# Two-layer modulated convolution and pooling mixer with product-key weight retrieval

A Trainium2 kernel in raw Bass, and a series of changes to it. Each change is traced through the code, then its result is given.

SP streams weight tiles into the four slots of `raw`; ACT copies each into `high`, DVE writes the remainder into `low`, and PE multiplies `high` with `mov_h` and `mov_l`, and `low` with `mov_h`, into PSUM banks. `raw_full`, `high_ready`, `low_ready` and `product` count tiles, so each engine waits for the count that makes a slot full or free. Beside this stream DVE accumulates the modulation blocks of `w_mod` into `macc`, partly through the double-buffered `mtile`, PE sums them over the partitions, and DVE adds the bias into `mod`. Layer 0 mixes tokens with a gated convolution and layer 1 with windowed pooling, each followed by a residual update of `X`. A retrieval stage with up and down products then adds to `X` again, and semaphores alone order the five queues.

## The inputs

The reference program's inputs, by name, type and shape:

~~~text
x: float32 [1, 256, 1024]
c: float32 [1, 1024]
norm1_g: float32 [2, 1024]
norm2_g: float32 [2, 1024]
w_mod: float32 [2, 1024, 6144]
b_mod: float32 [2, 6144]
conv_w_in: float32 [1, 1024, 3072]
conv_w: float32 [1, 3, 1024]
conv_w_out: float32 [1, 1024, 1024]
pool_w_in: float32 [1, 1024, 1024]
pool_w_grp: float32 [1, 4, 256, 256]
pool_scale: float32 [1, 1024]
pool_w_out: float32 [1, 1024, 1024]
peer_w_q: float32 [2, 1024, 2048]
peer_k1: float32 [2, 128, 128]
peer_k2: float32 [2, 128, 128]
peer_u: float32 [2, 16384, 1024]
peer_v: float32 [2, 16384, 1024]
final_g: float32 [1024]
~~~

## The kernel

This version passes the check below. Parts that the changes do not touch are left out, as marked.

~~~python
from contextlib import ExitStack
import concourse.bass as bass
from concourse import mybir
F32 = mybir.dt.float32
F32R = mybir.dt.float32r
BF16 = mybir.dt.bfloat16
U32 = mybir.dt.uint32
ALU = mybir.AluOpType
ACT = mybir.ActivationFunctionType
AX_X = mybir.AxisListType.X
P = 128
D = 1024
DC = D // P
T = 256
TC = T // P
LAYERS = 2
NEXT = 5
MODS = 6
HEADS = 8
KEYS = 128
TOPK = 16
HALF = KEYS // 2
EPS = 1e-6
RING = 4
AHEAD = 3
WINDOWS = (16, 8, 4, 2)
PAD = max(WINDOWS)
TAPS = 3
SET = 8
SETS = P // SET
PAIRS = SET // 2
TURN = 76
FIRST_SET = 80
BANKS = 4
FOLDS = BANKS + KEYS - FIRST_SET
PARTS = 3
CHUNK = 1024
CHUNKS = KEYS * P // CHUNK
WRING = 4
WTILES = 2
GROUPS = KEYS // WTILES
LOWEST = -3.0e38
C_C, C_N1, C_N2 = 0, 8, 24
C_BM = 40
C_CW = C_BM + LAYERS * MODS * DC
C_PS = C_CW + TAPS * DC
C_FG = C_PS + DC
C_IOTA = C_FG + DC
C_EYE = C_IOTA + P
C_CNT = C_EYE + P
SMALL = C_CNT + len(WINDOWS) * PAD
HEAD = [(m, k) for m in (1, 0) for k in range(DC)]
RAW_K = (1, 3, 5)
STREAM = [[("conv_in", 24), ("conv_out", 8), ("query", 16), ("up", KEYS), ("down", KEYS)],
          [("pool_in", 8), ("pool_group", 4), ("pool_out", 8), ("query", 16), ("up", KEYS), ("down", KEYS)]]
def places():
    at, n = {}, 0
    for layer, runs in enumerate(STREAM):
        for name, tiles in runs:
            at[layer, name] = n
            n += tiles
    return at, n
class Steps:
    def __init__(self, eng, sem):
        self.eng, self.sem, self.n = eng, sem, 0
    def did(self, ins):
        ins.then_inc(self.sem, 1)
        self.n += 1
        return self.n
    def need(self, value):
        self.eng.wait_ge(self.sem, value)
    def link(self, ins):
        self.need(self.did(ins))
def program(nc, small, x_in, k_t, w_mod, conv_in, conv_out, query, up, down, pool_in, pool_group, pool_out,
            x_spill, out):
    AT, TILES = places()
# ... lines 77 to 81 left out
    with ExitStack() as ctx:
        def sb(name, shape, dt):
            return ctx.enter_context(nc.sbuf_tensor(name, shape, dt))
        def sem(name):
            return ctx.enter_context(nc.semaphore(name))
        A = sb("acts", [P, KEYS * T], F32)
# ... lines 88 to 109 left out
        table = [nc.dram_tensor(f"table{n}", (P * KEYS * P, 1), F32, kind="Internal").ap() for n in range(LAYERS)]
# ... lines 111 to 116 left out
        def part(a, n):
            return A[:, a:a + n]
        X = part(0, DC * T).rearrange("p (c t) -> p c t", c=DC)
# ... lines 120 to 136 left out
        Z = part(B0 + 2560, DC * T).rearrange("p (c t) -> p c t", c=DC)
        UP = part(B0 + 4864, DC * (PAD + T)).rearrange("p (c t) -> p c t", c=DC)
        W1 = part(B0 + 7168, 2 * (PAD + T)).rearrange("p (c t) -> p c t", c=2)
        W2 = part(B0 + 7936, 2 * (PAD + T)).rearrange("p (c t) -> p c t", c=2)
        WS = part(B0 + 8704, 2 * PAD).rearrange("p (c t) -> p c t", c=2)
        ROWS = TC * HEADS
        E = part(B0, TC * D).rearrange("p (tc n) -> p tc n", tc=TC)
        B1 = TURN * T
        Q = part(B1, 2 * HEADS * T).rearrange("p (n t) -> p n t", n=2 * HEADS)
        S = part(B1 + 4096, ROWS * 2 * KEYS)
        EQ = part(B1 + 8192, 2 * 2 * TOPK * TOPK)
        o = B1 + 9216
        SC = part(o, T)
        FL = part(o + 256, T).bitcast(U32)
        IDX = part(o + 512, 2 * T).bitcast(U32)
        AB = part(o + 1024, 4 * TOPK).bitcast(U32)
        EX = part(o + 1088, 2 * T)
        GT1 = part(o + 1600, P)
        PLACE = part(o + 1600 + P, TOPK)
        SUM = part(o + 1856, ROWS)
        RS = part(o + 1872, ROWS)
# ... lines 158 to 164 left out
        def psum(name, n):
            return ctx.enter_context(nc.psum_tensor(name, [P, n, 512], F32))
# ... lines 167 to 218 left out
        GROUP = range(AT[1, "pool_group"], AT[1, "pool_group"] + 4)
        def tile_row(s):
            return raw[:, s]
        def taken_of(n, v):
            return v[:, 0:D // 2] if isinstance(n, int) and n in GROUP else v
        def flat(t):
            return t[:].rearrange("p a b -> p (a b)")
        def side(m):
            return acc[:, m % 4] if m % 4 < 2 else ps[:, m % 4 - 2]
        def turned_back(c):
            b = (ps, acc)[c // 4]
            return b[:, c % 4 // 2, (c % 2) * T:(c % 2 + 1) * T]
        block = ctx.enter_context(nc.Block())
        @block.sync
        def _(sp):
            sp.sem_inc(mtile_used, 2)
            sp.sem_inc(next_used, NEXT)
            sp.dma_start(sm[:], small).then_inc(small_in, 16)
            def load(layer, name, j, s):
                n0 = AT[layer, name]
                static = isinstance(j, int)
                if not static or n0 + j >= RING:
                    sp.wait_ge(low_ready, j + (n0 - RING + 1))
                src = tiles_of[name, layer]
                src = src[j] if static else src[bass.ds(j, 1)].rearrange("a p n -> (a p) n")
                sp.dma_start(tile_row(s), src).then_inc(raw_full[s], 16)
            def load_mod(layer, m, k, t, slot):
                sp.wait_ge(mtile_used, t + 1)
                sp.dma_start(mtile[:, slot], w_mod[layer, k * P:(k + 1) * P, m * D:(m + 1) * D]
                             ).then_inc(mtile_in[slot], 16)
            for n, (m, k) in enumerate(HEAD):
                if n == 2:
# ... lines 251 to 271 left out
            def run(layer, name, tiles, first=0):
                with sp.Fori(0, tiles // RING) as i:
                    for s in range(RING):
                        load(layer, name, i * RING + (first + s), s)
            def clear(layer, at):
                cols = bass.ds(at, CHUNK) if not isinstance(at, int) else slice(at, at + CHUNK)
                sp.dma_start(rows[layer][:, cols], nothing).then_inc(zeroed[layer], 16)
            sp.wait_ge(const_ready, 5)
            for layer in range(LAYERS):
                if layer == 1:
                    run(1, "pool_in", 8)
                    for q in range(4):
                        sp.wait_ge(low_ready, GROUP[q] - RING + 1)
                        sp.dma_start(raw[:, q, 0:D // 2], pool_group[q][:, 0:D // 2]).then_inc(raw_full[q], 16)
                    run(1, "pool_out", 8)
# ... lines 287 to 335 left out
        def _(pool):
# ... lines 337 to 351 left out
            def fetch(layer, i, s, free):
                if free is not None:
                    pool.wait_ge(weighed, free)
                n = WTILES * P
                at = i * (WRING * n) + s * n
                cols = bass.ds(at, n) if not isinstance(at, int) else slice(at, at + n)
                nc.gpsimd.dma_start(wt[s], rows[layer][:, cols]).then_inc(wt_in[s], 16)
            for layer in range(LAYERS):
# ... lines 360 to 363 left out
                for s in range(WRING):
                    if s == 1:
                        pool.wait_ge(product, AT[layer, "down"] + RING)
                    fetch(layer, 0, s, layer * GROUPS - WRING + s + 1 if layer else None)
                with pool.Fori(0, GROUPS // WRING - 1) as i:
# ... lines 369 to 371 left out
        def _(act):
            act.sem_inc(evac_act, 2)
            act.sem_inc(evac_dve, 2)
            def round_tile(n, s):
                act.wait_ge(product, n + 1)
                nc.scalar.activation(taken_of(n, flat(high[s])), taken_of(n, tile_row(s)), ACT.Copy
                                     ).then_inc(high_ready, 1)
            def arrived(k, s):
                act.wait_ge(raw_full[s], k * 16)
            def ahead(i, n0, s):
                t = s + AHEAD
                arrived(i + (n0 // RING + t // RING + 1), t % RING)
                round_tile(i * RING + (n0 + t), t % RING)
            def second_half(i, n, bank_, to):
                act.wait_ge(product, i * RING + (n + 1 + RING))
                nc.scalar.activation(to, bank_[:, T:2 * T], ACT.Copy).then_inc(half_out, 1)
            def load_table(func):
                warm_count[0] += 1
                nc.scalar.activation(warm[:], eps[:], func).then_inc(warmed, 1)
                act.wait_ge(warmed, warm_count[0])
            warm_count = [0]
            def square(c):
                nc.scalar.activation(sq[:, c], X[:, c], ACT.Square).then_inc(sq_done, 1)
            def norm(k):
                if k == 0:
                    act.wait_ge(x_in_s, 16)
                    for c in range(DC):
                        square(c)
                elif k % 2:
                    act.dma_start(x_spill, flat2(X)).then_inc(spilled, 16)
                act.wait_ge(stat_done, k + 1)
                nc.scalar.activation(sd, gp[:, 0, 0:TC], ACT.Sqrt, bias=eps[:, 0:1],
                                     scale=1.0 / D).then_inc(sd_done, 1)
                if k == 4:
                    return
                def first_tile(n):
                    arrived(1, n)
                    nc.scalar.activation(flat(high[n]), tile_row(n), ACT.Copy).then_inc(high_ready, 1)
                if k == 0:
                    first_tile(0)
                shift = mod[:, (3 * (k % 2)) * DC:(3 * (k % 2) + 1) * DC]
                act.wait_ge(mod_taken, 6 if k == 0 else 4 * (2, 4, 6, 6)[k])
                for c in range(DC):
                    if k == 0 and c == DC // 2:
                        first_tile(1)
                        act.wait_ge(mod_taken, 8)
                    act.wait_ge(xr_done, DC * k + c + 1)
                    nc.scalar.activation(mov_h[:, c], xr[:, c], ACT.Identity,
                                         bias=shift[:, c:c + 1]).then_inc(mh_done, 1)
                if k == 0:
                    first_tile(2)
            def flat2(v):
                return v.rearrange("p c t -> p (c t)")
            def split_z(free, ready):
                for c in range(DC):
                    act.wait_ge(*free(c))
                    act.wait_ge(*ready(c))
                    nc.scalar.activation(mov_h[:, c], Z[:, c], ACT.Copy).then_inc(mh_done, 1)
            def only_round(n0, tiles):
                with act.Fori(0, tiles // RING) as i:
                    for s in range(RING):
                        ahead(i, n0, s)
            def conv_in_rounds(n0):
                for t in range(3 * DC - 1):
                    ahead(t // RING, n0, t % RING)
                    if t % 3 == 0:
                        act.wait_ge(evac_dve, 2 + t)
                        act.wait_ge(product, n0 + t + 1 + RING)
                        nc.scalar.activation(cs[:, t // 3 % 2], ps[:, t % 2, 0:T], ACT.Copy).then_inc(evac_dve, 1)
                split_z(lambda c: (freed, c + 1), lambda c: (evac_dve, 2 + 3 * (c + 1)))
                ahead((3 * DC - 1) // RING, n0, (3 * DC - 1) % RING)
            def round_and_square(n0, evac0):
                for c in range(DC + 1):
                    if c < DC:
                        ahead(c // RING, n0, c % RING)
                    if c:
                        act.wait_ge(evac_dve, 2 + evac0 + c)
                        nc.scalar.activation(sq[:, c - 1], X[:, c - 1], ACT.Square).then_inc(sq_done, 1)
            act.dma_start(keys, k_t[0]).then_inc(keys_in, 16)
            act.wait_ge(small_in, 16)
            nc.scalar.activation(ctmp[:], sm[:, C_C:C_C + DC], ACT.Exp, scale=-1.0).then_inc(cexp, 1)
            act.wait_ge(const_ready, 2)
            load_table(ACT.Sqrt)
            for layer in range(LAYERS):
# ... lines 456 to 460 left out
                else:
                    n0 = AT[1, "pool_in"]
                    for j in range(8):
                        ahead(j // RING, n0, j % RING)
                        act.wait_ge(product, n0 + j + 1 + RING)
                        nc.scalar.activation(UP[:, j, PAD:PAD + T], ps[:, j % 2, 0:T], ACT.Copy).then_inc(evac_dve, 1)
                    split_z(lambda c: (product, AT[1, "pool_group"] + RING), lambda c: (z_ready, c + 1))
                    n0 = AT[1, "pool_group"]
                    for j in range(4):
                        ahead(0, n0, j)
                        act.wait_ge(product, n0 + j + 1 + RING)
                        for c in range(2 * j, 2 * j + 2):
                            nc.scalar.activation(mov_h[:, c], side(j)[:, (c % 2) * T:(c % 2 + 1) * T], ACT.Copy,
                                                 scale=sm[:, C_PS + c:C_PS + c + 1]).then_inc(mh_done, 1)
                    round_and_square(AT[1, "pool_out"], 44)
                norm(norm_k + 1)
# ... lines 477 to 494 left out
                def gelu(i, first, s):
                    ahead(i, n0 + first, s)
                    act.wait_ge(product, i * RING + (n0 + first + s + 1 + RING))
                    nc.scalar.activation(A[:, bass.ds(i * (RING * T) + (first + s) * T, T)],
                                         ps[:, s % 2, 0:T], ACT.Gelu).then_inc(evac_act, 1)
                def gelus(first, trips):
                    with act.Fori(0, trips) as i:
                        for s in range(RING):
                            gelu(i, first, s)
# ... lines 504 to 521 left out
                def place(i, s):
                    return A[:, bass.ds(i * (RING * T) + (FIRST_SET + s) * T, T)]
                def gelu_sum(i, s):
                    act.wait_ge(folded, i * RING + (k0 + s + 1))
                    nc.scalar.activation(place(i, s), place(i, s), ACT.Gelu).then_inc(evac_act, 1)
# ... lines 527 to 535 left out
                def last_gelu(j):
                    act.wait_ge(folded, k0 + j - FIRST_SET + 1)
                    h = A[:, j * T:(j + 1) * T]
                    nc.scalar.activation(h, h, ACT.Gelu).then_inc(evac_act, 1)
                def weight(g, s, group):
                    act.wait_ge(weighed, group + (layer * GROUPS + 1))
                    nc.scalar.activation(mov_h[:, s], A[:, bass.ds(g * T, T)] if not isinstance(g, int)
                                         else A[:, g * T:(g + 1) * T], ACT.Copy).then_inc(wh_ready, 1)
                for j in range(KEYS - RING, KEYS):
                    if j == KEYS - 1:
# ... lines 546 to 578 left out
                def evac(b):
                    act.wait_ge(acc_done, 3 * layer + b + 1)
                    nc.scalar.activation(E[:, b % 2, (b // 2) * 512:(b // 2 + 1) * 512], acc[:, b, :], ACT.Copy
                                         ).then_inc(acc_out_act, 1)
                def squares(c0):
                    for c in range(c0, c0 + DC // 2):
                        act.wait_ge(x_ready, layer * DC + c + 1)
                        square(c)
# ... lines 587 to 597 left out
        def _(dve):
            steps = Steps(dve, step)
            did, need, link = steps.did, steps.need, steps.link
            def turn(v, n):
                return v.rearrange("p (r n) -> p r n", n=n)
            def rest_of(n):
                if n < TILES:
                    dve.wait_ge(high_ready, n + 1)
                    w = taken_of(n, flat(high[n % RING])).bitcast(F32)
                    nc.vector.tensor_tensor(taken_of(n, flat(low[n % RING])), taken_of(n, tile_row(n % RING)),
                                            w, ALU.subtract).then_inc(low_ready, 1)
            def slot(n):
                rest_of(n + AHEAD)
            dve.wait_ge(cexp, 1)
            link(nc.vector.tensor_scalar(ctmp[:], ctmp[:], 1.0, None, ALU.add))
            link(nc.vector.reciprocal(ctmp[:], ctmp[:]))
            link(nc.vector.tensor_tensor(cact[:], ctmp[:], sm[:, C_C:C_C + DC], ALU.mult))
            link(nc.vector.tensor_tensor(own, eye, sm[:, C_IOTA:C_IOTA + KEYS], ALU.mult))
            link(nc.vector.tensor_reduce(tok[:], own, AX_X, ALU.add))
            link(nc.vector.tensor_copy(twice, sm[:, C_IOTA:C_IOTA + KEYS].unsqueeze(2).broadcast_to([P, KEYS, 2])))
            link(nc.vector.tensor_copy(iota, twice))
            link(nc.vector.tensor_reduce(same32[:, 0:32], eye.rearrange("p (r i) -> p i r", i=32), AX_X, ALU.add))
            nc.vector.tensor_copy(same32[:, 32:P].rearrange("p (r i) -> p r i", i=32),
                                  same32[:, 0:32].unsqueeze(1).broadcast_to([P, 3, 32])).then_inc(same_ready, 1)
            def add_mod(m, tile, k, first):
                c = cact[:, k:k + 1]
                if first:
                    return nc.vector.tensor_scalar(macc[:, m], tile, c, None, ALU.mult)
                return nc.vector.scalar_tensor_tensor(macc[:, m], tile, c, macc[:, m], ALU.mult, ALU.add)
            def head_block(m, k, n0=0, n1=D):
                dve.wait_ge(mhead_in[HEAD.index((m, k))], 16)
                v, c, to = mhead[:, m, k, n0:n1], cact[:, k:k + 1], macc[:, m, n0:n1]
                if k == 0:
                    return nc.vector.tensor_scalar(to, v, c, None, ALU.mult)
                return nc.vector.scalar_tensor_tensor(to, v, c, to, ALU.mult, ALU.add)
            def finish_shift(c0, c1):
                dve.wait_ge(shift_half, c0 // (DC // 2) + 1)
                nc.vector.tensor_tensor(mod[:, c0:c1], acc[:, c0 // (DC // 2), c0:c1], sm[:, C_BM + c0:C_BM + c1],
                                        ALU.add).then_inc(mod_taken, 2)
            sums = [0]
            def finish_mod(layer, m0, m1):
                sums[0] += 1
                dve.wait_ge(msum_done, sums[0] - (sums[0] > 2))
                a, b = m0 * DC, m1 * DC
                bm = C_BM + layer * MODS * DC
                if sums[0] <= 2:
                    nc.vector.tensor_tensor(mod[:, a:b], gp[:, 1, a:b], sm[:, bm + a:bm + b],
                                            ALU.add).then_inc(mod_taken, 4)
                else:
                    for r in range(4):
                        q = slice(32 * r, 32 * r + 32)
                        got = gp[q, 1, 4 * a:4 * b].rearrange("p (n four) -> p n four", four=4)[:, :, r]
                        nc.vector.tensor_tensor(mod[q, a:b], got, sm[q, bm + a:bm + b], ALU.add
                                                ).then_inc(mod_taken, 1)
                dve.wait_ge(mod_taken, 4 * sums[0])
            def quarters(m):
                nc.vector.tensor_reduce(msum[:, m], macc[:, m].rearrange("p (j i) -> p j i", i=32), AX_X, ALU.add,
                                        apply_transpose=True).then_inc(quarters_done, 1)
            def norm(k):
# ... lines 657 to 682 left out
                def scaled(c):
                    dst = xr[:, c] if k < 4 else A[:, B0 + c * T:B0 + (c + 1) * T]
                    nc.vector.scalar_tensor_tensor(dst, X[:, c], weight[:, c:c + 1], gp[:, 0, T:2 * T], ALU.mult,
                                                   ALU.mult).then_inc(xr_done, 1)
                def rest(c):
                    moved[0] += 1
                    dve.wait_ge(mh_done, moved[0])
                    nc.vector.scalar_tensor_tensor(mov_l[:, c], xr[:, c], shift[:, c:c + 1],
                                                   mov_h[:, c].bitcast(F32), ALU.add,
                                                   ALU.subtract).then_inc(ml_done, 1)
                if k == 0:
# ... lines 694 to 707 left out
                    rest_of(0)
                    dve.wait_ge(mod_taken, 8)
                    for c in range(DC):
                        rest(c)
# ... lines 712 to 723 left out
            moved = [0]
            def split_z(c0=0, c1=DC):
                for c in range(c0, c1):
                    moved[0] += 1
                    dve.wait_ge(mh_done, moved[0])
                    nc.vector.tensor_tensor(mov_l[:, c], Z[:, c], mov_h[:, c].bitcast(F32),
                                            ALU.subtract).then_inc(ml_done, 1)
            def bank(n0, j):
                slot(n0 + j)
                dve.wait_ge(product, n0 + j + 1 + RING)
                return ps[:, j % 2, 0:T]
            def use_mtile(m, k, t, slot_):
                dve.wait_ge(mtile_in[slot_], t)
                add_mod(m, mtile[:, slot_], k, False).then_inc(mtile_used, 1)
            def shift2(c):
                dve.wait_ge(shift2_in[c % 2], (c // 2 + 1) * 16)
                if c:
                    dve.wait_ge(shift2_used, c)
                add_mod(3, mhead[:, 1, c], c, c == 0).then_inc(shift2_used, 1)
            def residual(n0, layer):
                t0 = layer * (DC - 2)
                def add_squares(c):
                    if c >= 2:
                        dve.wait_ge(total_done, t0 + c - 1)
                    dve.wait_ge(sq_done, (2 * layer + 1) * DC + c + 1)
                    nc.vector.tensor_tensor(total, sq[:, 0] if c == 1 else total, sq[:, c],
                                            ALU.add).then_inc(total_done, 1)
                for c in range(DC):
                    if layer or c:
                        slot(n0 + c)
                    if layer == 0 and 0 < c < DC - 1:
                        shift2(c)
                    if c >= 2:
                        add_squares(c - 1)
                    if layer == 0 and c == 0:
                        finish_mod(0, 2, 3)
                    if layer == 0 and c == 1:
                        dve.wait_ge(mtile_used, 2 + 2 * DC)
                        quarters(4)
                    dve.wait_ge(product, n0 + c + 1 + RING)
                    nc.vector.scalar_tensor_tensor(X[:, c], ps[:, c % 2, 0:T], mod[:, 2 * DC + c:2 * DC + c + 1],
                                                   X[:, c], ALU.mult, ALU.add).then_inc(evac_dve, 1)
                    if layer == 0 and c == 0:
                        slot(n0)
                        use_mtile(4, DC - 1, DC * 16, 1)
                if layer == 0:
                    shift2(DC - 1)
                    dve.wait_ge(shift2_used, DC)
                    quarters(3)
            def retrieval(layer, n0):
                tile = [0]
                def beside():
                    slot(n0 + tile[0])
                    tile[0] += 1
                def four(p):
                    return [(r, side, S[:, (2 * p + r) * 2 * KEYS + side * KEYS:][:, 0:KEYS])
                            for r in range(2) for side in range(2)]
                def index(p, r, side):
                    a = ((2 * p + r) * 2 + side) * TOPK
                    return IDX[:, a:a + TOPK]
                def best(p, r):
                    a = (2 * p + r) * TOPK
                    return SC[:, a:a + TOPK], FL[:, a:a + TOPK]
# ... lines 787 to 931 left out
                def over(v, n):
                    v = v[:, k * SET:(k + 1) * SET].rearrange("p (h two) -> p h two", two=2)
                    return v.unsqueeze(2).broadcast_to([P, PAIRS, n, 2])
                def number(a, b):
                    return iota[:, a:b].unsqueeze(1).broadcast_to([P, PAIRS, b - a, 2])
# ... lines 937 to 946 left out
            def weigh(layer, half, k):
                u = k % 2
                dve.wait_ge(scattered, (2 * layer + half) * SETS + k + 1)
                a = A[:, half * B0:half * B0 + HALF * T].rearrange("p (g t) -> p g t", t=T)
                a = a[:, :, P + k * SET:P + (k + 1) * SET]
                g = gp[:, u, :].rearrange("p (t g) -> p g t", t=SET)
                nc.vector.tensor_tensor(a, a, g, ALU.mult).then_inc(weighted, 1)
            def weigh_first(layer, q):
                dve.wait_ge(wt_in[q % WRING], 16 * (layer * (GROUPS // WRING) + q // WRING + 1))
                a = A[:, WTILES * q * T:WTILES * (q + 1) * T].rearrange("p (g t) -> p g t", t=T)[:, :, 0:P]
                nc.vector.tensor_tensor(a, a, wt[q % WRING].rearrange("p (g t) -> p g t", t=P),
                                        ALU.mult).then_inc(weighed, 1)
            halves = [0]
            def fold(bank_, at):
                halves[0] += 1
                dve.wait_ge(half_out, halves[0])
                return nc.vector.tensor_tensor(A[:, at:at + T], bank_[:, 0:T], A[:, at:at + T], ALU.add)
            def two_sets(half, k):
                for n in range(2):
                    weigh(layer, half, k + n)
                for n in range(2, 4):
                    if k + n < SETS:
                        hots(half, k + n)
            for layer in range(LAYERS):
                if layer == 0:
                    norm(0)
                    n0 = AT[0, "conv_in"]
                    dve.wait_ge(const_ready, 4)
                    for j in range(DC):
                        q = j % 2
                        w = [sm[:, C_CW + k * DC + j:C_CW + k * DC + j + 1] for k in range(TAPS)]
                        slot(n0 + 3 * j)
                        use_mtile(2, j, (j + 1) * 16, 0)
                        if j < DC - 1:
                            slot(n0 + 3 * j + 1)
                        dve.wait_ge(product, n0 + 3 * j + 2 + RING)
                        p = ps[:, (3 * j + 1) % 2, 0:T]
                        dve.wait_ge(evac_dve, 2 + 3 * j + 1)
                        nc.vector.tensor_tensor(vp[:, q, 2:2 + T], p, cs[:, q], ALU.mult).then_inc(evac_dve, 1)
                        dve.wait_ge(evac_dve, 2 + 3 * j + 2)
                        link(nc.vector.tensor_scalar(cv[:, 0], vp[:, q, 0:T], w[0], None, ALU.mult))
                        link(nc.vector.scalar_tensor_tensor(cv[:, 1], vp[:, q, 1:1 + T], w[1], cv[:, 0],
                                                            ALU.mult, ALU.add))
                        three = did(nc.vector.scalar_tensor_tensor(cv[:, 2], vp[:, q, 2:2 + T], w[2], cv[:, 1],
                                                                   ALU.mult, ALU.add))
                        if j < DC - 1:
                            slot(n0 + 3 * j + 2)
                        else:
                            split_z(0, 4)
                        dve.wait_ge(product, n0 + 3 * j + 3 + RING)
                        need(three)
                        nc.vector.tensor_tensor(Z[:, j], ps[:, (3 * j + 2) % 2, 0:T], cv[:, 2],
                                                ALU.mult).then_inc(evac_dve, 1)
                        if j == DC - 1:
                            split_z(4)
                            slot(n0 + 3 * j + 1)
                            dve.wait_ge(mtile_used, 2 + 2 * j + 1)
                            quarters(2)
                            slot(n0 + 3 * j + 2)
                        else:
                            use_mtile(4, j, (j + 1) * 16, 1)
                            dve.wait_ge(mtile_used, 2 + 2 * j + 2)
                        if j == DC - 4:
                            shift2(0)
                    residual(AT[0, "conv_out"], 0)
                    norm(1)
                else:
                    norm(2)
                    n0 = AT[1, "pool_in"]
                    link(nc.vector.memset(UP[:, :, 0:PAD], 0.0))
                    def window(g, w):
                        dve.wait_ge(evac_dve, 2 + 32 + 2 * g + 2)
                        src, span, spare = UP[:, 2 * g:2 * g + 2], 1, [W1, W2]
                        end = PAD + T
                        while span < w:
                            dst = spare[0]
                            lo = 2 * span - 1
                            link(nc.vector.tensor_tensor(dst[:, :, lo:end], src[:, :, lo:end],
                                                         src[:, :, lo - span:end - span], ALU.add))
                            src, span, spare = dst, 2 * span, spare[::-1]
                        u = UP[:, 2 * g:2 * g + 2]
                        z = Z[:, 2 * g:2 * g + 2]
                        counts = sm[:, C_CNT + g * PAD:C_CNT + (g + 1) * PAD].unsqueeze(1).broadcast_to([P, 2, PAD])
                        link(nc.vector.tensor_tensor(WS, src[:, :, PAD:2 * PAD], counts, ALU.mult))
                        link(nc.vector.scalar_tensor_tensor(z, src[:, :, PAD:end], 1.0 / w, u[:, :, PAD:end],
# ... lines 1032 to 1034 left out
                    for g in range(len(WINDOWS)):
                        for j in (2 * g, 2 * g + 1):
                            slot(n0 + j)
                        if g == len(WINDOWS) - 1:
                            split_z(0, 2 * g)
                        window(g, WINDOWS[g])
                    split_z(DC - 2, DC)
                    n0 = AT[1, "pool_group"]
                    slot(n0)
                    for j in range(4):
# ... lines 1045 to 1072 left out
                def low_weight(g):
                    if g < KEYS:
                        s = g % RING
                        dve.wait_ge(wh_ready, g + (layer * KEYS + 1))
                        nc.vector.tensor_tensor(mov_l[:, s], A[:, g * T:(g + 1) * T], mov_h[:, s].bitcast(F32),
                                                ALU.subtract).then_inc(wl_ready, 1)
# ... lines 1079 to 1133 left out
                def evac(b):
                    nc.vector.tensor_copy(E[:, b % 2, (b // 2) * 512:(b // 2 + 1) * 512], acc[:, b, :]
                                          ).then_inc(acc_out_dve, 1)
                def add_to_x(c0):
                    for c in range(c0, c0 + DC // 2):
                        if c % 2 == 0:
                            dve.wait_ge(back, (layer * DC + c) // 2 + 1)
                        nc.vector.scalar_tensor_tensor(X[:, c], turned_back(c),
                                                       mod[:, 5 * DC + c:5 * DC + c + 1], X[:, c],
                                                       ALU.mult, ALU.add).then_inc(x_ready, 1)
# ... lines 1144 to 1162 left out
        def _(pe):
# ... lines 1164 to 1166 left out
            def sum_scale():
                sums[0] += 1
                for c in range(DC):
                    ins = nc.tensor.matmul(gp[:, 1, DC + c:DC + c + 1], macc[:, 1, c * P:(c + 1) * P],
                                           ones[:, 0:1], start=True, stop=True)
                ins.then_inc(msum_done, 1)
            def raw_shift(k):
                pe.wait_ge(mhead_in[HEAD.index((0, k))], 16)
                for c in range(DC):
                    nc.tensor.matmul(acc[:, c // (DC // 2), c:c + 1], mhead[:, 0, k, c * P:(c + 1) * P], cact[:, k:k + 1],
                                     start=(k == RAW_K[0] and c % (DC // 2) == 0), stop=False, skip_group_check=True)
            def sum_shift(c0, c1):
                for c in range(c0, c1):
                    ins = nc.tensor.matmul(acc[:, c // (DC // 2), c:c + 1], macc[:, 0, c * P:(c + 1) * P], ones[:, 0:1],
                                           start=False, stop=True, skip_group_check=True)
                ins.then_inc(shift_half, 1)
            quartered = [0]
            def add_quarters(m0, m1):
                pe.wait_ge(mod_taken, 4 * sums[0])
                sums[0] += 1
                quartered[0] += m1 - m0
                pe.wait_ge(quarters_done, quartered[0])
                n = D // 32
                nc.tensor.matmul(gp[:, 1, m0 * n:m1 * n], same32[:],
                                 msum[:, m0:m1].rearrange("p m n -> p (m n)"),
                                 start=True, stop=True).then_inc(msum_done, 1)
            def keep_warm(n):
                for _ in range(n):
                    nc.tensor.matmul(acc[:, 3, 0:P], zeros[:], zeros[:], start=True, stop=True)
            def token_sums(src, first, last):
                for tc in range(TC):
                    ins = nc.tensor.matmul(gp[:, 0, tc:tc + 1], src[:, tc * P:(tc + 1) * P], ones[:, 0:1],
                                           start=(first and tc == 0), stop=last, skip_group_check=True)
                if last:
                    ins.then_inc(stat_done, 1)
            def square_sums(k, c0, c1):
                for c in range(c0, c1):
                    pe.wait_ge(sq_done, DC * k + c + 1)
                    token_sums(sq[:, c], c == 0, c == DC - 1)
            def total_sums(k):
                pe.wait_ge(total_done, (k // 2 + 1) * (DC - 2))
                token_sums(total, True, False)
                square_sums(k, DC - 1, DC)
            def spread(k):
                for tc in range(TC):
                    pe.wait_ge(diag_done, TC * k + tc + 1)
                    ins = nc.tensor.matmul(gp[:, 0, T + tc * P:T + (tc + 1) * P], ones[:], diag[:, tc],
                                           start=True, stop=True)
                ins.then_inc(spread_done, 1)
            moved = [0]
            def moving(c):
                pe.wait_ge(ml_done, moved[0] * DC + c + 1)
            def first_two(layer, name, evac, evac0):
                late = name == "conv_in"
                pe.wait_ge(evac, evac0 + 2)
                def one(s, w, m, c, first, last):
                    return nc.tensor.matmul(ps[:, s, 0:T], w[s][:, c], m[:, c], start=first, stop=last)
                def highs(c):
                    pe.wait_ge(mh_done, moved[0] * DC + c + 1)
                    one(0, high, mov_h, c, c == 0, False)
                if late:
                    pe.wait_ge(high_ready, 1)
                    for c in range(DC // 2):
                        highs(c)
                    pe.wait_ge(low_ready, 1)
                    for c in range(DC // 2):
                        one(0, low, mov_h, c, False, False)
                    pe.wait_ge(high_ready, 2)
                    for c in range(DC // 2):
                        one(1, high, mov_h, c, c == 0, False)
                    for c in range(DC // 2, DC):
                        highs(c)
                        one(0, low, mov_h, c, False, False)
                        one(1, high, mov_h, c, False, False)
                    pe.wait_ge(low_ready, 2)
                    for c in range(DC):
                        one(1, low, mov_h, c, False, False)
                else:
                    pe.wait_ge(low_ready, AT[layer, name] + 2)
                    for c in range(DC):
                        highs(c)
                        one(0, low, mov_h, c, False, False)
                        one(1, high, mov_h, c, c == 0, False)
                        one(1, low, mov_h, c, False, False)
                lag = DC // 2
                for c in range(DC + lag):
                    if c < DC:
                        moving(c)
                        ins = one(0, high, mov_l, c, False, c == DC - 1)
                        if c == DC - 1:
                            ins.then_inc(product, 1)
                    if c >= lag:
                        ins = one(1, high, mov_l, c - lag, False, c - lag == DC - 1)
                ins.then_inc(product, 1)
            def three(dst, s, c, mv, first, last, skip=False):
                for n, (w, m) in enumerate(((high, mov_h), (high, mov_l), (low, mov_h))):
                    ins = nc.tensor.matmul(dst, w[s][:, c], m[:, mv], start=(first and n == 0),
                                           stop=(last and n == 2), skip_group_check=skip)
                return ins
# ... lines 1266 to 1282 left out
            def project(layer, name, i, s, evac, evac0, last=False):
                pe.wait_ge(low_ready, i * RING + (AT[layer, name] + s + 1))
                pe.wait_ge(evac, i * RING + (evac0 + s + 1))
                for c in range(0 if name == "query" else DC):
# ... lines 1287 to 1312 left out
            for layer in range(LAYERS):
# ... lines 1314 to 1341 left out
                else:
                    pe.wait_ge(evac_act, 2 + out_act)
                    run(1, "pool_in", 8, evac_dve, 32, True)
                    for s in range(RING):
                        pe.wait_ge(low_ready, AT[1, "pool_group"] + s + 1)
                        if s == 2:
                            pe.wait_ge(evac_dve, 2 + 32 + 8)
# ... lines 1349 to 1362 left out
                def up_tile(i, first, s, per=RING):
                    pe.wait_ge(low_ready, i * per + (n0 + first + s + 1))
                    pe.wait_ge(evac_act, i * per + (out_act + 16 + first + s + 1))
                    for c in range(DC):
                        ins = three(ps[:, s % 2, 0:T], s % RING, c, c, c == 0, c == DC - 1)
                    ins.then_inc(product, 1)
                def scores(n):
# ... lines 1370 to 1372 left out
                    elif n == 1:
                        pe.wait_ge(mod_taken, 4 * sums[0])
                    else:
                        pe.wait_ge(score_out, 8 * layer + n - 1)
# ... lines 1377 to 1408 left out
                def late_tile(i, s, freeing=False):
                    pe.wait_ge(low_ready, i * 12 + (n0 + FIRST_SET + s + 1))
                    pe.wait_ge(folded, i * 12 + (layer * FOLDS + s + 1))
                    side_by_side(side(s), s % RING, freeing).then_inc(product, 1)
                    if s % 6 == 3:
                        scatter(0, i, s // 6 * 2, 4)
                        scatter(0, i, s // 6 * 2 + 1, 4)
# ... lines 1416 to 1425 left out
                for half in range(2):
                    def down_banks(s, banks, closing, opening=False):
# ... lines 1428 to 1436 left out
                        return ins
                    def arrived(i, s, per=RING):
                        pe.wait_ge(low_ready, i * per + (n0 + half * HALF + s + 1))
                        pe.wait_ge(wl_ready, i * per + (layer * KEYS + half * HALF + s + 1))
                    def down_tile(i, s, per=RING, opening=False):
                        arrived(i, s, per)
                        down_banks(s % RING, range(4), False, opening).then_inc(product, 1)
# ... lines 1444 to 1455 left out
                    else:
# ... lines 1457 to 1461 left out
                        for s in range(RING):
                            arrived(HALF // RING - 1, s)
                            down_banks(s, (0, 1), s == RING - 1)
                def turn_back(c0):
                    pe.wait_ge(acc_out_act, 2 * layer + c0 // 4 + 1)
                    pe.wait_ge(acc_out_dve, 2 * layer + c0 // 4 + 1)
                    for c in range(c0, c0 + DC // 2):
                        for tc in range(TC):
# ... lines 1470 to 1486 left out
def kernel(**inputs):
# ... lines 1488 to 1491 left out
    def chunks(v):
        v = v.reshape(-1, DC, P)
        return v.transpose(2, 0, 1).reshape(P, -1)
    def tiles(w):
        k, n = w.shape
        return w.reshape(k // P, P, n // P, P).transpose(2, 1, 0, 3).reshape(n // P, P, k)
# ... lines 1498 to 1525 left out
    for name, v in arrays.items():
        arrays[name] = v = np.ascontiguousarray(v)
        args.append(nc.dram_tensor(name, v.shape, mybir.dt.from_np(v.dtype), kind="ExternalInput").ap())
    x_spill = nc.dram_tensor("x_spill", (P, DC * T), F32, kind="Internal").ap()
    out = nc.dram_tensor("out", (P, DC * T), F32, kind="ExternalOutput").ap()
# ... lines 1531 to 1535 left out
~~~

## The check

Each version is built for the chip and then run in the instruction-level simulator with its race detector on. The run must end, and the outputs must be finite and agree with the reference within bounds. A version can fail by a data race (a PSUM bank conflict among them), a semaphore race, a deadlock, NaN or inf, wrong values, a read of memory that it has not written, or a refusal by the build. The simulator fills memory that was never written with NaN and refuses most reads of bytes that still belong to an earlier tile.

## Change 1, to the kernel above

~~~diff
--- before.py
+++ after.py
@@ -749,8 +749,7 @@
                     nc.vector.tensor_tensor(total, sq[:, 0] if c == 1 else total, sq[:, c],
                                             ALU.add).then_inc(total_done, 1)
                 for c in range(DC):
-                    if layer or c:
-                        slot(n0 + c)
+                    slot(n0 + c)
                     if layer == 0 and 0 < c < DC - 1:
                         shift2(c)
                     if c >= 2:
@@ -763,9 +762,6 @@
                     dve.wait_ge(product, n0 + c + 1 + RING)
                     nc.vector.scalar_tensor_tensor(X[:, c], ps[:, c % 2, 0:T], mod[:, 2 * DC + c:2 * DC + c + 1],
                                                    X[:, c], ALU.mult, ALU.add).then_inc(evac_dve, 1)
-                    if layer == 0 and c == 0:
-                        slot(n0)
-                        use_mtile(4, DC - 1, DC * 16, 1)
                 if layer == 0:
                     shift2(DC - 1)
                     dve.wait_ge(shift2_used, DC)
~~~

In `residual`, the change makes the first `slot(n0 + c)` call unconditional and deletes the later `slot(n0)` together with `use_mtile(4, DC - 1, DC * 16, 1)`. Two things are to be checked: whether `high_ready` reaches the count `slot(n0)` needs before the first `X` update, and whether `macc[:, 4]` receives every block and `mtile_used` reaches the `2 + 2 * DC` awaited before `quarters(4)`.

ACT rounds three first tiles, and `conv_in_rounds` rounds tiles 3 to 26, so `high_ready` stands at 27. The moved `slot(n0)` is `rest_of(27)` and waits for 28. `round_and_square` calls `ahead` for `c = 0` in front of its first `evac_dve` wait, which `if c:` guards. That rounding needs `product` at 28, which DVE awaited before writing `Z[:, 7]`, and the load of tile 27 needs `low_ready` at 24 where 27 are given. The count arrives without any `X` update.

`macc[:, 4]` is fed by `use_mtile(4, j, ...)` under the `else`, for j = 0 to 6. The deleted call was the one for block 7. `mtile_used` starts at 2, gains 8 from `use_mtile(2, ...)` and 7 from these, and stops at 17.

At c = 1 DVE waits for `2 + 2 * DC` = 18. DVE alone raises the count further, and all its remaining work is behind this wait. `X[:, 1]` is never updated, so `evac_dve` stays at 2 + 24 + 1 = 27 and `low_ready` at 29. ACT cannot square `X[:, 1]`, PE cannot reuse its bank, and SP cannot load tile 33: a deadlock.

Verdict: it deadlocks.

Result: the version deadlocked.

~~~text
DeadlockException: Deadlock detected!
simulate(): machine quiescent with 44 timeline(s) still parked — deadlock:
  core 0 I-191: parked on SemWait { wait: SyncWait { sync_type: semaphore, id: 105, ant_name: Some("low_ready"), wait_mode: sem_ge_imm, wait_value: Some(30), wait_reg: None }, receive_overhead_ns: 0 }
  core 0 I-2058: parked on SemWait { wait: SyncWait { sync_type: semaphore, id: 107, ant_name: Some("evac_dve"), wait_mode: sem_ge_imm, wait_value: Some(28), wait_reg: None }, receive_overhead_ns: 8 }
  core 0 I-2060: parked on DeviceAcquire { device: Engine { engine: Activation, component: WAIT_STAGE }, role: OTHER, parts: DeviceParts { mask: 65535, mode: 0 } }
[cut]
~~~

## Change 2, to the kernel above

This one passes the check and is taken as given; a later change starts from it.

~~~diff
--- before.py
+++ after.py
@@ -749,8 +749,7 @@
                     nc.vector.tensor_tensor(total, sq[:, 0] if c == 1 else total, sq[:, c],
                                             ALU.add).then_inc(total_done, 1)
                 for c in range(DC):
-                    if layer or c:
-                        slot(n0 + c)
+                    slot(n0 + c)
                     if layer == 0 and 0 < c < DC - 1:
                         shift2(c)
                     if c >= 2:
@@ -763,9 +762,6 @@
                     dve.wait_ge(product, n0 + c + 1 + RING)
                     nc.vector.scalar_tensor_tensor(X[:, c], ps[:, c % 2, 0:T], mod[:, 2 * DC + c:2 * DC + c + 1],
                                                    X[:, c], ALU.mult, ALU.add).then_inc(evac_dve, 1)
-                    if layer == 0 and c == 0:
-                        slot(n0)
-                        use_mtile(4, DC - 1, DC * 16, 1)
                 if layer == 0:
                     shift2(DC - 1)
                     dve.wait_ge(shift2_used, DC)
@@ -999,15 +995,14 @@
                                                 ALU.mult).then_inc(evac_dve, 1)
                         if j == DC - 1:
                             split_z(4)
-                            slot(n0 + 3 * j + 1)
-                            dve.wait_ge(mtile_used, 2 + 2 * j + 1)
-                            quarters(2)
-                            slot(n0 + 3 * j + 2)
-                        else:
-                            use_mtile(4, j, (j + 1) * 16, 1)
-                            dve.wait_ge(mtile_used, 2 + 2 * j + 2)
+                            for t in (1, 2):
+                                slot(n0 + 3 * j + t)
+                        use_mtile(4, j, (j + 1) * 16, 1)
+                        dve.wait_ge(mtile_used, 2 + 2 * j + 2)
                         if j == DC - 4:
                             shift2(0)
+                        elif j == DC - 1:
+                            quarters(2)
                     residual(AT[0, "conv_out"], 0)
                     norm(1)
                 else:
~~~

## Change 3, to the kernel above

~~~diff
--- before.py
+++ after.py
@@ -404,22 +404,16 @@
                                      scale=1.0 / D).then_inc(sd_done, 1)
                 if k == 4:
                     return
-                def first_tile(n):
-                    arrived(1, n)
-                    nc.scalar.activation(flat(high[n]), tile_row(n), ACT.Copy).then_inc(high_ready, 1)
                 if k == 0:
-                    first_tile(0)
+                    for n in range(AHEAD):
+                        arrived(1, n)
+                        nc.scalar.activation(flat(high[n]), tile_row(n), ACT.Copy).then_inc(high_ready, 1)
                 shift = mod[:, (3 * (k % 2)) * DC:(3 * (k % 2) + 1) * DC]
-                act.wait_ge(mod_taken, 6 if k == 0 else 4 * (2, 4, 6, 6)[k])
+                act.wait_ge(mod_taken, 4 * (2, 4, 6, 6)[k])
                 for c in range(DC):
-                    if k == 0 and c == DC // 2:
-                        first_tile(1)
-                        act.wait_ge(mod_taken, 8)
                     act.wait_ge(xr_done, DC * k + c + 1)
                     nc.scalar.activation(mov_h[:, c], xr[:, c], ACT.Identity,
                                          bias=shift[:, c:c + 1]).then_inc(mh_done, 1)
-                if k == 0:
-                    first_tile(2)
             def flat2(v):
                 return v.rearrange("p c t -> p (c t)")
             def split_z(free, ready):
~~~

In ACT's `norm(0)`, the change rounds all `AHEAD` first tiles before the `mov_h` loop and replaces the waits for `mod_taken` at 6 and then 8 by one wait for 8. Two things are to be checked: whether `raw_full` rises for those tiles without work that ACT issues later, and whether `mod_taken` reaches 8 before any `mh_done` increment of that loop.

`arrived(1, n)` waits for 16 on `raw_full[n]`, which is one DMA per slot. For tiles 0 to 2 `load` either skips its `low_ready` wait or awaits `j + (n0 - RING + 1)`, at most -1. `load_mod` waits on `mtile_used`, which SP opens at 2. A value of 3 needs `use_mtile(2, 0, ...)`, and DVE issues that behind `rest_of(3)`, which awaits `high_ready` at 4; so the design already needs tiles 0 to 3 loaded ahead of such a wait. The three copies go to separate slots of `high` in their first use, and no later ACT work feeds them.

`mod_taken` is raised in `finish_mod` by 4 and in `finish_shift` by 2, both on DVE. DVE's `dve.wait_ge(mod_taken, 8)` stands before its first `rest(c)`, the place where it first waits on `mh_done`, so all eight increments are issued earlier. PE's `highs(4)` needs an increment that already lay behind the wait for 8, so the sums feeding `finish_shift` precede `first_two`. Eight covers every column of `shift`, and `xr_done` still orders each `xr[:, c]`.

Verdict: it passes the check.

Result: the version passed the check.

## Change 4, on top of change 2

~~~diff
--- before.py
+++ after.py
@@ -632,7 +632,7 @@
                 return nc.vector.scalar_tensor_tensor(to, v, c, to, ALU.mult, ALU.add)
             def finish_shift(c0, c1):
                 dve.wait_ge(shift_half, c0 // (DC // 2) + 1)
-                nc.vector.tensor_tensor(mod[:, c0:c1], acc[:, c0 // (DC // 2), c0:c1], sm[:, C_BM + c0:C_BM + c1],
+                nc.vector.tensor_tensor(mod[:, c0:c1], acc[:, 0, c0:c1], sm[:, C_BM + c0:C_BM + c1],
                                         ALU.add).then_inc(mod_taken, 2)
             sums = [0]
             def finish_mod(layer, m0, m1):
~~~

The change makes `finish_shift` read bank 0 of `acc` for every column range instead of the bank selected by `c0 // (DC // 2)`. Two things are to be checked: whether `acc[:, 0, c0:c1]` holds the sums that `raw_shift` and `sum_shift` produce for each range passed in, and whether the `shift_half` wait orders each such read against PE's writes to that bank.

`raw_shift` and `sum_shift` write column c to `acc[:, c // (DC // 2), c:c + 1]`. With `DC // 2` = 4, columns 0 to 3 lie in bank 0 and columns 4 to 7 in bank 1. Each `finish_shift` call adds 2 to `mod_taken`, and ACT awaits 6 before column 0 and 8 at `c == DC // 2`, so the calls cover 0 to 3 and then 4 to 7. The first call reads `acc[:, 0, 0:4]`, which holds its sums. The second reads `acc[:, 0, 4:8]`, where neither function has put anything. The start flag at c = 0 does not fill it: the Trainium skill, "PSUM — Partial Sum Buffer", says such a matmul clears bits, not data. `keep_warm` touches only `acc[:, 3, 0:P]`.

`sum_shift` raises `shift_half` on its last matmul, and the second call waits for 2. Matmuls complete in program order, so all these writes to both banks are finished by then. The order holds, but the bank is wrong: DVE reads four columns of `acc` that were never written, and a chip would add stale data into `mod[:, 4:8]`.

Verdict: it reads memory that it has not written, or goes out of bounds.

Result: the version read memory that it had not written, or went out of bounds.

~~~text
RuntimeError: Attempt to read data for psum tensor acc (id: 3) accessed memory that's uninitialized
~~~
